# A change to a kernel

A Trainium2 kernel in Tile for eight cores. Each change is traced through the code before it is run; then its result is given, and at the end why.

## The inputs

From the reference program:

~~~python
D_MODEL = 1024
BATCH = 1
SEQ = 512
DEPTH = 2
N_MIXERS = 2
PLE_DIM = 256
ATT_HEADS = 16
ATT_HEAD_DIM = 64
ATT_WIDTH = ATT_HEADS * ATT_HEAD_DIM
QUERY_BLOCK = 128
REC_HEADS = 8
REC_KEY_DIM = 128
REC_VAL_DIM = 128
REC_WIDTH = REC_HEADS * REC_KEY_DIM
REC_VWIDTH = REC_HEADS * REC_VAL_DIM
CHUNK = 64
N_ATT_LAYERS = (DEPTH + 1) // 2
N_REC_LAYERS = DEPTH // 2
EPS = 1e-6
DEPTH_2 = 1
HEAD_DIM = 64
N_HEADS_A = 8
N_HEADS_B = 8
WIDTH_A = N_HEADS_A * HEAD_DIM
WIDTH_B = N_HEADS_B * HEAD_DIM
ROPE_DIM = HEAD_DIM // 4
ROPE_THETA = 500000.0
IDX_HEADS = 8
IDX_DIM = 64
TOPK_MAX = 256
BLOCK_Q = 128
D_FF = 4 * D_MODEL
IN_SPLITS = (WIDTH_A, WIDTH_A, WIDTH_A,
             WIDTH_B, WIDTH_B, WIDTH_B,
             IDX_HEADS * IDX_DIM, IDX_DIM,
             IDX_HEADS,
             D_MODEL, D_MODEL)
IN_COLS = sum(IN_SPLITS)
_drawn_inputs = setup_float32
def setup_float32(seed=0):
    out = dict(first_inputs(seed))
    for name, value in second_inputs(seed + 1).items():
        if name != "x":
            out[name + "_2"] = value
    return out
def setup_float32(seed=0):
    import zlib
    import numpy as np
    out = dict(_drawn_inputs(seed))
    spreads = {}
    factors = {'b_ada_2': 4.807, 'g_post_mix_2': 3.677, 'g_pre_ffn_2': 3.712, 'g_post_ffn_2': 3.82}
    for name, (base, spread) in spreads.items():
        noise = np.random.default_rng([zlib.crc32(name.encode()), seed]).standard_normal(out[name].shape)
        drawn = base * np.exp(spread * noise) if base else spread * noise
        out[name] = __import__('jax').numpy.asarray(drawn.astype(out[name].dtype))
    for name, factor in factors.items():
        out[name] = (out[name] * factor).astype(out[name].dtype)
    return out
def setup_inputs():
    return {k: jnp.asarray(v).astype(jnp.bfloat16) for k, v in setup_float32(0).items()}
~~~

## The kernel

This version passes the check below. Parts that the changes do not touch are left out, as marked.

~~~python
import math
import numpy as np
import ml_dtypes
import concourse.bass as bass
from concourse import mybir
BF = mybir.dt.bfloat16
F32 = mybir.dt.float32
H16 = mybir.dt.float16
ALU = mybir.AluOpType
ACT = mybir.ActivationFunctionType
AX = mybir.AxisListType
ALL = ("core_a", "core_b", "hbm")
# ... lines 13 to 24 left out
def host_consts():
# ... lines 26 to 32 left out
    blocks["strict01"] = (p < f) * 1.0
# ... lines 34 to 83 left out
class Coll:
    def __init__(self, tc, shared, sems):
        self.ctx = tc.collective(replica_groups=GROUPS, shared_outs=shared, sems=sems)
        self.cc = self.ctx.__enter__()
        self.i = 0
    def send(self, dst, src, repeat=None, rearrange=None, acquire=None):
        sem = self.cc.sems[self.i]
        self.i += 1
        kw = {"repeat": repeat} if repeat else {"rearrange": rearrange}
        inc = self.cc.remote_dma_broadcast_einops(dst, src, remote_sem=sem, **kw)
        return (sem, inc, [dst if acquire is None else acquire])
    def close(self, waits):
        for sem, inc, acq in waits:
            self.cc.wait_inc(sem, inc, acquire=acq)
        self.ctx.__exit__(None, None, None)
class Kern:
# ... lines 100 to 113 left out
    def bank(self, b, shape=(128, 512), dt=F32):
        return self.ps.tile(list(shape), dt, name=self.nm(f"b{b}"), tag=f"b{b}")
    def tmp(self, shape, dt, tag, bufs=None):
        return self.tp.tile(list(shape), dt, name=self.nm(tag), tag=tag, bufs=bufs)
    def act_t(self, shape, dt, name, tag=None):
        return self.ap.tile(list(shape), dt, name=self.nm(name), tag=tag or name)
# ... lines 120 to 155 left out
    def warm(self, n, bank=7):
        t = self.bank(bank)
        for _ in range(n):
            self.nc.tensor.matmul(t[:], lhsT=self.C["ident"], rhs=self.t16[:, 0:512], start=True, stop=True)
    def rstd_of(self, cols, bank, extra=None):
# ... lines 161 to 188 left out
    def norm_T_dg(self, u16, r, banks, name):
        nc = self.nc
        dg = self.tmp([128, 128], H16, "dg")
        nc.vector.tensor_scalar(dg[:], self.C["ident"], r[:], None, ALU.mult)
        uT = self.act_t([128, 8, 64], H16, name, tag="uT")
        for h in range(2):
            pt = self.bank(banks[h], (128, 4, 64))
            for j in range(4):
                nc.tensor.matmul(pt[:, j], lhsT=u16[:, j * 128:(j + 1) * 128], rhs=dg[:, h * 64:(h + 1) * 64], start=True, stop=True)
            if h == 0:
                nc.vector.tensor_copy(uT[:, 0:4, :], pt[:])
            else:
                e = nc.scalar.copy(uT[:, 4:8, :], pt[:])
        return uT, e
    def start(self):
# ... lines 204 to 215 left out
        nc.scalar.preload_act_table_set("natural_log_exp_and_others")
        for a in range(1, 4):
            self.ld(self.xf[:, a], xv[:, a])
        self.C = {k: self.t16[:, o:o + w] for k, (o, w) in off.items()}
# ... lines 220 to 239 left out
    def norm0(self):
# ... lines 241 to 254 left out
        def dg_mm(a):
            dg = self.tmp([128, 128], H16, "dg")
            nc.vector.tensor_scalar(dg[:], self.C["ident"], r[:, a:a + 1], None, ALU.mult)
# ... lines 258 to 262 left out
        def rst(a):
            c = slice(a, a + 1)
# ... lines 265 to 291 left out
    def softmax_front(self, S, n, last=None):
        nc = self.nc
        nm = self.tmp([128, 1], F32, "nmax", bufs=4)
        nc.vector.tensor_reduce(nm[:], S[:, 0:n], AX.X, ALU.max, negate=True)
        P = self.tmp([128, 512], H16, "P", bufs=3)
        den = self.tmp([128, 1], F32, "den", bufs=4)
        nc.scalar.activation(P[:, 0:n], S[:, 0:n], ACT.Exp, bias=nm[:], accum_out=den[:])
        return P, den
    def softmax_mid(self, P, den, nb, bank):
        nc = self.nc
        rden = self.tmp([128, 1], F32, "rden", bufs=4)
        nc.vector.reciprocal(rden[:], den[:])
        dg = self.tmp([128, 128], H16, "dg")
        nc.vector.tensor_scalar(dg[:], self.C["ident"], rden[:], None, ALU.mult)
        pt = self.bank(bank, (128, 4, 128))
        for kb in range(nb):
            nc.tensor.matmul(pt[:, kb, :], lhsT=P[:, kb * 128:(kb + 1) * 128], rhs=dg[:], start=True, stop=True)
        return pt
    def softmax_evac(self, pt, nb, on_act=True):
        PT = self.tmp([128, 4, 128], H16, "PT", bufs=3)
        if on_act:
            self.nc.scalar.copy(PT[:, 0:nb, :], pt[:, 0:nb, :])
        else:
            self.nc.vector.tensor_copy(PT[:, 0:nb, :], pt[:, 0:nb, :])
        return PT
    def plain_T(self, src16, bank, name, tag):
        nc = self.nc
        pt = self.bank(bank, (128, 4, 2, 64), H16)
        for j in range(4):
            nc.tensor.transpose(pt[:, j], src16[:, j * 128:(j + 1) * 128], self.C["ident"])
        hT = self.act_t([128, 8, 64], H16, name, tag=tag)
        nc.vector.tensor_copy(hT[:, 0:4, :], pt[:, :, 0, :])
        nc.scalar.copy(hT[:, 4:8, :], pt[:, :, 1, :])
# ... lines 325 to 331 left out
    def ple_pre(self, pn, w, b1, b2):
# ... lines 333 to 335 left out
        pt = self.bank(b1, (128, 2, 64), H16)
        for k in range(2):
            nc.tensor.transpose(pt[:, k, :], ph[:, k * 128:(k + 1) * 128], self.C["ident"][0:64, 0:64])
        pT = self.tmp([128, 2, 64], H16, "pT", bufs=1)
        nc.vector.tensor_copy(pT[:], pt[:])
        ps = self.bank(b2)
        self.pairs(ps, lambda k: pT[:, k, :], lambda k, h: w[:, k, h * 512:(h + 1) * 512], range(2))
        pp = self.act_t([128, 512], F32, "pp")
        nc.scalar.mul(pp[:], ps[:], 0.5)
        return pp
    def post(self, yT, wo, wg, gpost, pp, h, hTp, gpre, name, mid=None, mid2=None):
# ... lines 347 to 350 left out
        py = self.bank(1)
# ... lines 352 to 358 left out
        for e in range(2):
            sl = slice(e * 256, e * 256 + 256)
            nc.vector.tensor_tensor(t16[:, sl], py[:, sl], gpost[:, sl], ALU.mult)
            pt = self.bank(2 + e, (128, 2, 2, 64), H16)
            for j in range(2):
                nc.tensor.transpose(pt[:, j], t16[:, (2 * e + j) * 128:(2 * e + j + 1) * 128], self.C["ident"])
            pts.append(pt)
# ... lines 366 to 369 left out
        nc.scalar.copy(hT[:, :, 2:4, :], pts[1][:].rearrange("p j h t -> p h j t"))
# ... lines 371 to 376 left out
        nc.scalar.copy(hg[:], ph[:])
# ... lines 378 to 389 left out
        S = [slice(0, 256), slice(256, 512)]
        for e in range(2):
            self.stt(pre[:, S[e]], pg[:, S[e]], r[:], hg[:, S[e]], ALU.mult, ALU.add)
            nc.scalar.activation(th[:, S[e]], pre[:, S[e]], ACT.Tanh, scale=0.5)
        for e in range(2):
            self.stt(t2[:, S[e]], th[:, S[e]], 1.0, pp[:, S[e]], ALU.add, ALU.mult)
        for e in range(2):
            nc.vector.tensor_tensor(h2[:, S[e]], h1[:, S[e]], t2[:, S[e]], ALU.add)
            s = self.tmp([128, 1], F32, "ss2", bufs=4)
            self.sumsq(h2[:, S[e]], s[:])
            sss.append(s[:])
        for e in range(2):
            if gpre is not None:
                nc.vector.tensor_tensor(u16[:, S[e]], h2[:, S[e]], gpre[:, S[e]], ALU.mult)
            else:
                nc.vector.tensor_copy(u16[:, S[e]], h2[:, S[e]])
# ... lines 406 to 409 left out
    def fox(self, U):
        nc, C = self.nc, self.C
        w = self.w0
        pf, pq, pk, pv, pg = self.bank(0), self.bank(1), self.bank(2), self.bank(4, (128, 4, 128)), self.bank(3)
        self.proj_T(U, lambda k: self.w0f[:, k, :], pf, 2)
        self.proj_T(U, lambda k: w[:, 0, k, :], pq)
# ... lines 416 to 420 left out
        nc.scalar.activation(a[:], a[:], ACT.Exp, scale=-1.0)
        nc.scalar.activation(a[:], a[:], ACT.Ln, bias=1.0)
        qz = self.qz
        nc.scalar.mul(qz[0][0:64, :], pq[0:64, :], 0.125)
        cs = self.tmp([2, 512], F32, "g2", bufs=1)
        nc.vector.tensor_tensor_scan(cs[:], m[:], a[:], 0.0, ALU.add, ALU.subtract)
        nc.scalar.mul(qz[1][64:128, :], pq[64:128, :], 0.125)
        kT = self.act_t([128, 512], H16, "kT")
        nc.scalar.copy(kT[:], pk[:])
# ... lines 430 to 432 left out
        nc.scalar.preload_act_table_set("exp_and_others")
        units = [(i, hd) for i in (3, 2, 1, 0) for hd in range(2)]
        Sb = [5, 6, 1, 2]
        Ss, fr, pt, PT = {}, {}, {}, {}
        def emit_S(t):
            i, hd = units[t]
            n = (i + 1) * 128
            S = Ss[t] = self.bank(Sb[t % 4])
            nc.tensor.matmul(S[:, 0:n], lhsT=qz[hd][:, i * 128:n], rhs=kT[:, 0:n], start=True, stop=False)
            nc.tensor.matmul(S[:, i * 128:n], lhsT=C["ident"], rhs=C["diagneg"], start=False, stop=False)
            nc.tensor.matmul(S[:, 0:n], lhsT=C["negsel"][:, hd * 128:(hd + 1) * 128], rhs=caug[:, 0:n], start=False, stop=True)
# ... lines 444 to 446 left out
        vN = self.act_t([128, 4, 128], H16, "vN")
        gs = self.act_t([128, 512], F32, "gs")
        po = [None, None]
        for t in range(11):
            if t < 8:
                fr[t] = self.softmax_front(Ss[t], (units[t][0] + 1) * 128)
            if 0 <= t - 1 < 8:
                pt[t - 1] = self.softmax_mid(*fr[t - 1], units[t - 1][0] + 1, (7, 0)[t % 2])
            if t == 2:
                nc.vector.tensor_copy(vN[:], pv[:])
            if 3 <= t + 3 < 8 and t + 3 > 2:
                emit_S(t + 3)
            if 0 <= t - 2 < 8:
                PT[t - 2] = self.softmax_evac(pt[t - 2], units[t - 2][0] + 1, on_act=(t % 2 == 1))
            if t < 4:
                self.proj_T(U, lambda k: w[:, 3, k, :], pg, ks=[2 * t, 2 * t + 1])
            if t == 4:
                th = self.tmp([128, 512], F32, "th", bufs=2)
                nc.scalar.activation(th[:], pg[:], ACT.Tanh, scale=0.5)
                self.stt(gs[:], th[:], 1.0, pg[:], ALU.add, ALU.mult)
            if t >= 3:
# ... lines 468 to 474 left out
                for kb in range(i + 1):
                    nc.tensor.matmul(po[i // 2][b:b + 64, o:o + 128], lhsT=vN[:, kb, b:b + 64], rhs=PT[t - 3][:, kb, :], start=(kb == 0), stop=(kb == i))
        return po, gs
    def hgrn(self, U):
        nc, C = self.nc, self.C
        w = self.w1
        pf, pq, pg, pi = self.bank(0), self.bank(1), self.bank(2), self.bank(3, (128, 4, 128))
        lo, hi = range(4), range(4, 8)
        wj = lambda j: (lambda k: w[:, j, k, :])
        self.proj_T(U, wj(1), pf, ks=lo)
        self.proj_T(U, wj(0), pq, ks=lo)
        self.proj_T(U, wj(1), pf, ks=hi)
        self.proj_T(U, wj(0), pq, ks=hi)
        self.proj_N(U, wj(2), pi)
        self.proj_T(U, wj(3), pg)
        H = [slice(0, 256), slice(256, 512)]
# ... lines 491 to 505 left out
        A, V = nc.scalar, nc.vector
        for e in range(2):
            A.activation(ef[:, H[e]], pf[:, H[e]], ACT.Exp, scale=-1.0)
            V.tensor_scalar(ef[:, H[e]], ef[:, H[e]], E40, None, ALU.min)
        for e in range(2):
            A.activation(l1[:, H[e]], ef[:, H[e]], ACT.Ln, scale=self.lb1[:], bias=1.0)
            A.activation(l2[:, H[e]], ef[:, H[e]], ACT.Ln, bias=1.0)
        dr = self.tmp([128, 7], F32, "dr", bufs=1)
        D = self.tmp([128, 7], F32, "D", bufs=1)
        for e in range(2):
            V.tensor_tensor_scan(Bf[:, H[e]], l1[:, H[e]], l2[:, H[e]], 0.0 if e == 0 else Bf[:, 255:256], ALU.add, ALU.subtract)
            a = slice(4 * e, 4 * e + 4)
            V.tensor_tensor(d[:, a], B[:, a], B[:, a, 31:32].broadcast_to([128, 4, 64]), ALU.subtract)
            A.activation(sg[:, H[e]], l2[:, H[e]], ACT.Exp, scale=-1.0)
            nc.gpsimd.tensor_scalar(kk[:, H[e]], sg[:, H[e]], self.nlb[:], self.plb[:], ALU.mult, ALU.add)
        for e in range(2):
            A.activation(em[:, H[e]], df[:, H[e]], ACT.Exp, scale=-1.0)
            A.activation(ep[:, H[e]], df[:, H[e]], ACT.Exp)
        V.tensor_tensor(dr[:], B[:, 1:8, 31], B[:, 0:7, 31], ALU.subtract)
        A.activation(D[:], dr[:], ACT.Exp)
        A.copy(iN[:], pi[:])
        eg = self.tmp([128, 512], F32, "g0", bufs=1)
        A.activation(eg[:], pg[:], ACT.Exp, scale=-1.0)
# ... lines 529 to 536 left out
        def kd_t(e):
            self.stt(kd[:, H[e]], em[:, H[e]], E80, kk[:, H[e]], ALU.min, ALU.mult)
# ... lines 539 to 541 left out
        def qd_s(e):
            self.stt(qd[:, H[e]], ep[:, H[e]], E80, pq[:, H[e]], ALU.min, ALU.mult)
# ... lines 544 to 551 left out
        def state(c):
            z = pz[c % 2][:, c // 2, :]
            t = self.tmp([128, 128], F32, "T")
            if c == 0:
                V.tensor_copy(t[:], z)
# ... lines 557 to 562 left out
        V.tensor_copy(kN[:, 0:2, :], pts[0][:])
        zz(range(4))
        kd_t(1)
        A.copy(kN[:, 2:4, :], pts[1][:])
# ... lines 567 to 569 left out
        V.tensor_scalar(eg[:], eg[:], E40, None, ALU.min)
        def mask(e, q):
            b = q * 64
            V.tensor_tensor(sT[b:b + 64, 2 * e:2 * e + 2, q, :], psc[e][b:b + 64, :, q, :], C["causT"][b:b + 64].unsqueeze(1).broadcast_to([64, 2, 64]), ALU.mult)
# ... lines 574 to 579 left out
        for c in range(7):
# ... lines 581 to 584 left out
            if c == 3:
                A.activation(eg[:], eg[:], ACT.Exp, scale=-1.0)
# ... lines 587 to 590 left out
            if c == 5:
                A.activation(o2[:, H[0]], pos[0][:].rearrange("p a b -> p (a b)"), ACT.Square)
            if c == 6:
                pm[0] = self.bank(5, (128, 256))
                nc.tensor.matmul(pm[0][:], lhsT=C["ones128"], rhs=o2[:, H[0]], start=True, stop=True)
# ... lines 596 to 602 left out
        V.tensor_tensor(og[:, H[0]], gs[:, H[0]], pos[0][:].rearrange("p a b -> p (a b)"), ALU.mult)
        A.activation(o2[:, H[1]], pos[1][:].rearrange("p a b -> p (a b)"), ACT.Square)
        pm[1] = self.bank(6, (128, 256))
        nc.tensor.matmul(pm[1][:], lhsT=C["ones128"], rhs=o2[:, H[1]], start=True, stop=True)
        self.warm(7, 2)
        A.activation(rs[0][:], rs[0][:], ACT.Exp, scale=-0.5)
        V.tensor_tensor(og[:, H[1]], gs[:, H[1]], pos[1][:].rearrange("p a b -> p (a b)"), ALU.mult)
        A.activation(rs[1][:], pm[1][:], ACT.Ln, bias=self.eps[:])
        A.activation(rs[1][:], rs[1][:], ACT.Exp, scale=-0.5)
        for e in range(2):
            last = V.tensor_tensor(y[:, H[e]], rs[e][:], og[:, H[e]], ALU.mult)
# ... lines 614 to 629 left out
    def ada_act(self):
        nc = self.nc
        th = self.const([128, 8], F32, "cth")
        nc.scalar.activation(th[:], self.cT[:], ACT.Tanh, scale=0.5)
# ... lines 634 to 640 left out
        nc.scalar.activation(tl[:], dl[:], ACT.Tanh, scale=0.5)
# ... lines 642 to 671 left out
    def ada_bc(self, banks):
        nc, pss = self.nc, []
        self.gbc = []
        for v, b in zip(self.gav, banks):
            ps = self.bank(b)
            for k in range(8):
                h, jj = k // 4, k % 4
                nc.tensor.matmul(ps[h * 64:(h + 1) * 64, jj * 128:(jj + 1) * 128], lhsT=v[:, k:k + 1].broadcast_to([128, 64]), rhs=self.C["ident"], start=True, stop=True)
# ... lines 680 to 686 left out
    def norm_mod_T(self, u16, r, G, sh, banks, name, pos=range(8)):
        nc = self.nc
        dg = self.tmp([128, 128], H16, "dg")
        nc.vector.tensor_scalar(dg[:], self.C["ident"], r[:], None, ALU.mult)
# ... lines 691 to 695 left out
        for k in (0, 1, 4, 5):
            nc.vector.tensor_scalar(uT[:, pos[k], :], pts[0][:, k % 4, k // 4, :], G[:, k:k + 1], sh[:, k:k + 1], ALU.mult, ALU.add)
        for k in (2, 3, 6, 7):
            e = nc.scalar.activation(uT[:, pos[k], :], pts[1][:, k % 4 - 2, k // 4, :], ACT.Identity, bias=sh[:, k:k + 1], scale=G[:, k:k + 1])
        return uT, e
    def rope(self, eng, src, out, n, m, tag):
        rn = self.rope_n[0:n]
        sh = [n, m, 8]
        cosb = rn[:, 0:8].unsqueeze(1).broadcast_to(sh)
        sinb = rn[:, 8:16].unsqueeze(1).broadcast_to(sh)
        x1, x2 = src[:, :, 0:8], src[:, :, 8:16]
        tt = [self.tmp(sh, F32, f"{tag}{j}", bufs=1) for j in range(4)]
        eng.tensor_tensor(tt[0][:], x1, cosb, ALU.mult)
        eng.tensor_tensor(tt[1][:], x2, sinb, ALU.mult)
        eng.tensor_tensor(tt[2][:], x2, cosb, ALU.mult)
        eng.tensor_tensor(tt[3][:], x1, sinb, ALU.mult)
        eng.tensor_tensor(out[:, :, 0:8], tt[0][:], tt[1][:], ALU.subtract)
        eng.tensor_tensor(out[:, :, 8:16], tt[2][:], tt[3][:], ALU.add)
    def indexer(self, uT, c, wqk):
        nc, C = self.nc, self.C
        A, V, P = nc.scalar, nc.vector, nc.tensor
        w = self.w2i
        pk, pw = self.bank(1, (64, 64)), self.bank(3, (128, 4))
        pq = [self.bank(2, (64, 4, 64)), self.bank(5, (64, 4, 64))]
        KO = (0, 1, 4, 5, 2, 3, 6, 7)
        for n, k in enumerate(KO):
            P.matmul(pk[:], lhsT=uT[:, k, :], rhs=w[:, k, 512:576], start=(n == 0), stop=(n == 7))
        def pqm(e, ks):
            for k in ks:
                P.matmul(pq[e][:].rearrange("p h d -> p (h d)"), lhsT=uT[:, k, :], rhs=w[:, k, e * 256:e * 256 + 256], start=(k == 0), stop=(k == 7))
        pqm(0, range(8))
        pqm(1, range(4))
        kq = self.act_t([64, 1, 64], H16, "kq")
        kf = self.tmp([64, 1, 16], F32, "kf", bufs=1)
        V.tensor_copy(kf[:, 0, :], pk[:, 0:16])
        V.tensor_copy(kq[:, 0, :], pk[:])
        self.rope(V, kf, kq, 64, 1, "ka")
        ptk = self.bank(0, (64, 64), H16)
        P.transpose(ptk[:], kq[:, 0, :], C["ident"][0:64, 0:64])
        pqm(1, range(4, 8))
        wv = w[:, :, 576:584].rearrange("p k (m e) -> p k e m", e=2)
        for e in range(2):
            for k in range(8):
                P.matmul(pw[e * 64:(e + 1) * 64, :], lhsT=uT[:, k, :], rhs=wv[:, k, e, :], start=(k == 0), stop=(k == 7))
        qk = self.act_t([64, 8, 64], H16, "qk")
        kTo = self.act_t([64, 64], H16, "kTo")
        qfs = [self.tmp([64, 4, 16], F32, f"qf{e}", bufs=1) for e in range(2)]
# ... lines 743 to 763 stand in the diff
        for m in range(4):
            V.tensor_scalar(wd[:, m], C["j64"].unsqueeze(1).broadcast_to([128, 2, 64]), wi[:, m:m + 1], None, ALU.mult)
        self.ada_bc_out(1)
        akq = self.act_t([128, 8, 64], H16, "akq", tag="kT")
        qfA = self.tmp([128, 8, 16], F32, "qfA", bufs=1)
        A.copy(akq[:], pA[:].rearrange("p (h d) -> p h d", h=8))
        A.copy(qfA[:], pA[:].rearrange("p (h d) -> p h d", h=8)[:, :, 0:16])
        self.rope(nc.gpsimd, qfA, akq, 128, 8, "rA")
        return qkT, wd, wk, ev, akq
    def scores(self, qkT, wd, bproj, at):
        nc = self.nc
        R = self.act_t([128, 4, 512], H16, "relR")
        kiT = self.kiT
        for m in range(4):
            ps = self.bank((0, 7, 2, 3)[m])
            nc.tensor.matmul(ps[:], lhsT=qkT[:, 2 * m:2 * m + 2, :], rhs=kiT[:].rearrange("p r f -> p (r f)"), start=True, stop=True)
            if m % 2:
                nc.scalar.activation(R[:, m, :], ps[:], ACT.Relu)
            else:
                nc.vector.tensor_scalar(R[:, m, :], ps[:], 0.0, None, ALU.max)
        bproj(range(4))
        raw, pis = self.bank(1), self.bank(4)
        for o in (raw, pis):
            for m in range(4):
                nc.tensor.matmul(o[:], lhsT=wd[:, m].rearrange("p a b -> p (a b)"), rhs=R[:, m, :], start=(m == 0), stop=(m == 3 and o is raw))
        nc.tensor.matmul(pis[:], lhsT=self.identb[:], rhs=self.caus[:], start=False, stop=True)
        bproj(range(4, 8))
        at()
        isc = self.act_t([128, 512], F32, "isc", tag="gs")
        nc.scalar.copy(isc[:], pis[:])
        mx = self.tmp([128, 1], F32, "mx", bufs=1)
        mn = self.tmp([128, 1], F32, "mn", bufs=1)
        nc.vector.tensor_reduce(mx[:], raw[:], AX.X, ALU.max)
        nc.vector.tensor_reduce(mn[:], raw[:], AX.X, ALU.min)
        rng = self.tmp([128, 1], F32, "rng", bufs=1)
        nc.vector.tensor_tensor(rng[:], mx[:], mn[:], ALU.subtract)
        tab = self.tmp([128, 5 * ROUNDS], F32, "tktab2", bufs=1)
        nc.vector.tensor_scalar(tab[:], self.tk[:, 4:4 + 5 * ROUNDS], rng[:], None, ALU.mult)
        return isc, mn, tab
    def select(self, isc, lo, tab, bg, bank):
        nc = self.nc
        V = nc.vector
        sgn, tgt = self.tk[:, 0:2], self.tk[:, 2:4]
        j1 = self.tmp([128, 512], BF, "junk", bufs=1)
        j2 = self.tmp([128, 512], BF, "junk2", bufs=1)
        base = self.tmp([128, 2], F32, "tkbase", bufs=2)
        thr = self.tmp([128, 2], F32, "thr", bufs=2)
        self.stt(thr[:], sgn, lo[:], tab[:, 0:2], ALU.mult, ALU.add)
        pj = None
        for r in range(ROUNDS):
# ... lines 814 to 821 left out
            V.tensor_scalar(j1[:], isc[:], thr[:, 0:1], 0.0, ALU.is_ge, ALU.add, accum_out=cnt[:, 0:1])
            fl = self.tmp([128, 2], BF, "fl", bufs=2)
            V.tensor_tensor(fl[:], cnt[:], tgt, ALU.is_ge)
# ... lines 825 to 833 left out
        mask = self.act_t([64, 512], H16, "mask")
        V.tensor_scalar(mask[:], isc[0:64, :], nlo[0:64, :], NEG, ALU.is_lt, ALU.mult)
        return mask
    def build(self):
# ... lines 838 to 840 left out
        C = self.C
        G = nc.gpsimd
# ... lines 843 to 849 left out
        self.kiT = self.const([64, 8, 64], H16, "kiT")
# ... lines 851 to 866 left out
        G.memset(self.eps[:], 1e-6)
        for t in self.qz:
            G.memset(t[:], 0.0)
        G.memset(self.caug[:], 0.0)
        yT = self.act_t([128, 8, 64], H16, "yT", tag="yTa")
        c = Coll(tc, [yT[:]], 1)
        G.memset(self.sT[:], 0.0)
        G.memset(self.modmine[:], 0.0)
        x16 = self.tmp([128, 512], H16, "u16", bufs=1)
        nc.gpsimd.tensor_copy(x16[:], self.xs[:])
        nc.gpsimd.tensor_copy(self.identb[:], C["ident"])
        po, gs = self.fox(U0)
        y = self.act_t([128, 512], H16, "y", tag="y")
        for e in (1, 0):
            ev = self.stt(y[:, e * 256:(e + 1) * 256], po[e][:], 0.5, gs[:, e * 256:(e + 1) * 256], ALU.mult, ALU.mult)
        c.close([c.send(yT[:], y[:].rearrange("p (s f) -> p s f", s=8), rearrange="R p S f -> S p R f")])
        self.warm(2)
        hT0 = self.plain_T(x16, 1, "hT0", "hT0")
        self.warm(3)
        pp0 = self.ple_pre(pn0, wpr0, 5, 0)
        self.gate(ev)
        self.w1 = wp.tile([128, 4, 8, 128], BF, name="w1", tag="w1")
        wr = ins["rec_w_in"][0].rearrange("(k p) c -> p k c", p=128)
        gpre1 = self.bc_rows(ins["norm_pre"][1], "gpre", tag="gpre")
        for j in (1, 0, 2, 3):
            self.ld(self.w1[:, j], wr[:, :, bass.ds(pid * 128 + j * 1024, 128)])
        wgA = wp.tile([128, 8, 1024], BF, name="wgA", tag="wC")
        w2 = ins["w_in_2"][0].rearrange("(k p) c -> p k c", p=128)
        for s in range(4):
            self.ld(wgA[:, 2 * s:2 * s + 2, :], w2[:, 2 * s:2 * s + 2, 3656:4680])
# ... lines 897 to 899 left out
        def mid0():
            self.modm = self.ada_mm(6)
            self.warm(2, 7)
        h, u16, r = self.post(yT, wo0, wg0, gpost0, pp0, self.xs, hT0, gpre1, "hS1", mid0, lambda: self.warm(2, 7))
        nc.scalar.preload_act_table_set("natural_log_exp_and_others")
        uT, ev = self.norm_T_dg(u16, r, (0, 6), "uT1")
        c.close([c.send(U1v[:, 0:4], uT[:, 0:4], repeat="R p k t -> S p k R t"), c.send(U1v[:, 4:8], uT[:, 4:8], repeat="R p k t -> S p k R t")])
        self.gate(ev)
        pn1, wpr1 = self.ple_load(1)
        gpost1 = self.bc_rows(ins["norm_post"][1], "gpost", tag="gpost")
        wg1 = self.load_full(ins["ple_w_gate"][1], "wg1", "wB")
        wo1 = self.load_full(ins["rec_w_out"][0], "wo1", "wA")
        h16 = self.tmp([128, 512], H16, "t16", bufs=1)
        nc.vector.tensor_copy(h16[:], h[:])
        mine = self.modmine
        nc.vector.tensor_tensor(mine[:, 0:6], self.modm[:], self.bT[:], ALU.add)
        hT1 = self.plain_T(h16, 4, "hT1", "hT0")
        self.warm(4)
        allm = self.const([128, 8, 8], F32, "modall")
        c = Coll(tc, [allm[:]], 1)
        c.close([c.send(allm[:], mine[:], repeat="R p f -> S p R f")])
        yT = self.act_t([128, 8, 64], H16, "yT", tag="yTb")
        c = Coll(tc, [yT[:]], 1)
        y, ev = self.hgrn(U1)
        c.close([c.send(yT[:], y[:].rearrange("p (s f) -> p s f", s=8), rearrange="R p S f -> S p R f")])
        pp1 = self.ple_pre(pn1, wpr1, 0, 3)
        self.gate(ev)
        nc.scalar.preload_act_table_set("exp_and_others")
        self.w2i = wp.tile([128, 8, 584], BF, name="w2i", tag="w0")
        for s in range(2):
            self.ld(self.w2i[:, 4 * s:4 * s + 4, :], w2[:, 4 * s:4 * s + 4, 3072:3656])
        self.rope_n = self.const([128, 16], F32, "ropen_t")
        self.caus = self.const([128, 512], BF, "caus_t")
        for e in range(2):
            self.ld(self.rope_n[e * 64:(e + 1) * 64, :], self.dram_tabs[0][bass.ds(pid * 64, 64), :])
            self.ld(self.caus[e * 64:(e + 1) * 64, :], self.dram_tabs[2][bass.ds(pid * 64, 64), :])
        self.tk = self.const([128, 4 + 5 * ROUNDS], F32, "tk")
        self.ld(self.tk[:], self.dram_tabs[3][:, :])
        wqk = wp.tile([128, 8, 1024], BF, name="w2qk", tag="wD")
        for s in range(4):
            self.ld(wqk[:, 2 * s:2 * s + 2, :], w2[:, 2 * s:2 * s + 2, 0:1024])
        w2h = self.w2h = self.act_t([128, 8, 4, 64], BF, "w2h", tag="U1")
        for n, o in enumerate((2048, 1536, 1024, 2560)):
            self.ld(w2h[:, :, n], w2[:, :, bass.ds(pid * 64 + o, 64)])
        self.ada_finish(allm)
        self.j01_t = self.const([128, 128], BF, "j01")
        nc.vector.tensor_scalar(self.j01_t[:], self.jf, 1024.0, None, ALU.mult)
        self.j01 = self.j01_t[:]
        U2, U2v = self.open_ag("U0")
# ... lines 949 to 955 stand in the diff
        w_a = c.send(U2v, uT[:], repeat="R p k t -> S p k R t")
        self.ada_bc_out(0)
        qkT, wd, wk, ev, akq = self.indexer(uT, c, wqk)
        c.close([w_a, wk])
        self.gate(ev)
        wgB = wp.tile([128, 8, 1024], BF, name="wgB", tag="wD")
        for s in range(4):
            self.ld(wgB[:, 2 * s:2 * s + 2, :], w2[:, 2 * s:2 * s + 2, 4680:5704])
        wup = wp.tile([128, 8, 1024], BF, name="wup", tag="wB")
        for b, nme in enumerate(("w_up_a_2", "w_up_b_2")):
            for s in range(2):
                self.ld(wup[b * 64:(b + 1) * 64, s * 4:s * 4 + 4, :], ins[nme][0].rearrange("(k p) c -> p k c", p=64)[:, s * 4:s * 4 + 4, :])
        wo2 = self.load_full(ins["w_out_2"][0], "wo2", "wA")
        kTall = wp.tile([64, 8, 512], H16, name="kTall", tag="wproj2")
        vall = wp.tile([128, 8, 4, 64], H16, name="vall", tag="wproj")
        ckv = Coll(tc, [kTall[:], vall[:]], 2)
        rounds = self.background(U2, uT, wgA, wgB, akq, ckv, kTall, vall)
        isc, lo, tab = self.scores(qkT, wd, self.s2["bproj"], self.s2["at"])
        mask = self.select(isc, lo, tab, lambda r: rounds[r](), 3)
        yTA = self.act_t([64, 8, 64], H16, "yTA")
        thA, thB = self.sel_attn(mask, vall, kTall, yTA)
        yTB = self.s2["yTB"]
        self.gate(self.y_ev)
        ff1 = wp.tile([128, 8, 512], BF, name="ff1", tag="w0")
        for s in range(4):
            self.ld(ff1[:, 2 * s:2 * s + 2, :], ins["w_ff1_2"][0].rearrange("(k p) c -> p k c", p=128)[:, 2 * s:2 * s + 2, :])
        ff2 = wp.tile([128, 4, 1024], BF, name="ff2", tag="w1")
        for s in range(4):
            self.ld(ff2[:, s:s + 1, :], ins["w_ff2_2"][0].rearrange("(k p) c -> p k c", p=128)[:, s:s + 1, :])
        U3, U3v = self.open_ag("U1")
        c = Coll(tc, [U3v], 2)
        u16, x2, r = self.post2(yTA, yTB, wup, wo2, h, thA, thB)
        self.warm(2)
        uT, ev = self.norm_mod_T(u16, r, self.G2, self.sh2, (0, 6), "uT3", (0, 1, 4, 5, 2, 3, 6, 7))
        c.close([c.send(U3v[:, 4 * e:4 * e + 4], uT[:, 4 * e:4 * e + 4], repeat="R p k t -> S p k R t") for e in range(2)])
        self.warm(7)
        recv = wp.tile([128, 2, 8, 256], BF, name="recv", tag="wD")
        c = Coll(tc, [recv[:, 0], recv[:, 1]], 2)
        self.ffn(U3, ff1, ff2, recv, c, x2)
    def background(self, U, uT, wgA, wgB, akq, ckv, kTall, vall):
        nc, C, W, tc = self.nc, self.C, self.w2h, self.tc
        st = self.s2 = {}
        A, V, P, G = nc.scalar, nc.vector, nc.tensor, nc.gpsimd
        kB, qB = self.qz[0][0:64], self.qz[1][0:64]
        kTA = self.act_t([64, 8, 64], H16, "qk")
        vN = self.act_t([128, 4, 128], H16, "vN")
        sps = [self.act_t([128, 512], H16, f"sp{kb}") for kb in range(4)]
        ez = [self.tmp([128, 512], F32, ("yn", "th", "yn", "th")[kb], bufs=2) for kb in range(4)]
        y = self.act_t([128, 512], H16, "y", tag="y")
        yTB = st["yTB"] = self.act_t([128, 8, 64], H16, "yTB", tag="yTa")
        nn = [512, 384, 256, 128]
        zb = [(0, 0), (7, 0), (2, 0), (7, 384)]
        def gate_mm(key, bank, w, a):
            if a == 0:
                st[key] = self.bank(bank)
            self.pairs(st[key], lambda k: uT[:, k, :], lambda k, hh: w[:, k, hh * 512:(hh + 1) * 512], range(2 * a, 2 * a + 2), first=(a == 0), last=(a == 3))
        def bproj(ks):
            if ks[0] == 0:
                st["pB"] = self.bank(5)
            for k in ks:
                P.matmul(st["pB"][:], lhsT=W[:, k, 0:2, :].rearrange("p a b -> p (a b)"), rhs=U[:, k, :], start=(k == 0), stop=(k == 7))
        def at():
            pt = st["pT"] = self.bank(6, (64, 8, 128), H16)
            for j in range(8):
                P.transpose(pt[:, j, :], akq[:, j, :], C["ident"])
        def v_half(e):
            if e == 0:
                st["pv"] = self.bank(4, (128, 4, 128))
            for j in (2 * e, 2 * e + 1):
                for k in range(8):
                    P.matmul(st["pv"][:, j, :], lhsT=U[:, k, j * 128:(j + 1) * 128], rhs=W[:, k, 2:4, :].rearrange("p a b -> p (a b)"), start=(k == 0), stop=(k == 7))
        def ex(kb):
            A.activation(ez[kb][:, 0:nn[kb]], st["z", kb], ACT.Exp)
            G.tensor_scalar(ez[kb][:, 0:nn[kb]], ez[kb][:, 0:nn[kb]], E40, None, ALU.min)
        def ln(kb):
# ... lines 1031 to 1037 stand in the diff
            P.matmul(out[:, 0:128], lhsT=C["ident"], rhs=C["diagnegT"], start=False, stop=False)
            P.matmul(out[:, 0:n], lhsT=C["trineg"], rhs=sps[kb][:, 0:n], start=False, stop=(kb == 3))
            for k2 in range(kb + 1, 4):
                P.matmul(out[:, (k2 - kb) * 128:n], lhsT=C["negones"], rhs=sps[k2][:, 0:nn[k2]], start=False, stop=(k2 == 3))
        def S(us):
            for u in us:
                s = st["S", u] = self.bank((1, 5, 2, 7)[u])
                for e in range(2):
                    P.matmul(s[e * 64:(e + 1) * 64, :], lhsT=st["qaT"][:, 2 * u + e, :], rhs=kTall[:, 2 * u + e, :], start=True, stop=False)
        def r0():
            A.copy(kB, st["pB"][0:64, :])
            A.mul(qB, st["pB"][64:128, :], 0.125)
            v_half(0)
            banks = {b: self.bank(b) for b in (0, 7, 2)}
            for kb in (3, 2, 1, 0):
                b, o = zb[kb]
                st["z", kb] = banks[b][:, o:o + nn[kb]]
                P.matmul(st["z", kb], lhsT=kB[:, kb * 128:(kb + 1) * 128], rhs=qB[:, kb * 128:512], start=True, stop=True)
        def r1():
            ex(3)
            ex(2)
            A.copy(kTA[:], st["pT"][:, :, 64:128])
            st["w1"] = ckv.send(kTall[:].rearrange("p h (r t) -> p h r t", r=8), kTA[:], repeat="R p h t -> S p h R t")
            v_half(1)
# ... lines 1062 to 1097 stand in the diff
        A, V, P = nc.scalar, nc.vector, nc.tensor
        vN, y, at23 = st["vN"], st["y"], st["at23"]
        fr, pt, PT = {}, {}, {}
# ... lines 1101 to 1157 stand in the diff
        nc = self.nc
        pa, pb = self.bank(0), self.bank(1)
        for p0, po, yy in ((0, pa, yTA), (64, pb, yTB)):
            for k in range(8):
                for hh in range(2):
                    nc.tensor.matmul(po[hh * 64:(hh + 1) * 64, :], lhsT=yy[p0:p0 + 64, k, :], rhs=wup[p0:p0 + 64, k, hh * 512:(hh + 1) * 512], start=(k == 0), stop=(k == 7))
        t1 = self.tmp([128, 512], F32, "pre", bufs=1)
        t2 = self.tmp([128, 512], F32, "t2", bufs=1)
        m16 = self.tmp([128, 512], H16, "t16", bufs=1)
        mT = self.act_t([128, 2, 4, 64], H16, "mT", tag="hT")
        self.stt(t1[:], thA[:], 1.0, pa[:], ALU.add, ALU.mult)
        for e in range(2):
            sl = slice(e * 256, e * 256 + 256)
            self.stt(t2[:, sl], thB[:, sl], 1.0, pb[:, sl], ALU.add, ALU.mult)
            nc.vector.tensor_tensor(m16[:, sl], t1[:, sl], t2[:, sl], ALU.add)
            pt = self.bank(2 + e, (128, 2, 2, 64), H16)
            for j in range(2):
                nc.tensor.transpose(pt[:, j], m16[:, (2 * e + j) * 128:(2 * e + j + 1) * 128], self.C["ident"])
            nc.scalar.mul(mT[:, :, 2 * e:2 * e + 2, :], pt[:].rearrange("p j h t -> p h j t"), 0.5)
        mTf = mT[:].rearrange("p h j t -> p (h j) t")
        py = self.bank(4)
        self.pairs(py, lambda k: mTf[:, k, :], lambda k, hh: wo2[:, k, hh * 512:(hh + 1) * 512], [0, 1, 4, 5, 2, 3, 6, 7])
        ss = self.tmp([128, 1], F32, "ss")
        self.sumsq(py[:], ss[:])
        t = self.tmp([128, 512], F32, "yn", bufs=2)
        nc.vector.tensor_tensor(t[:], py[:], self.gbc[0][:], ALU.mult)
        r = self.rstd_of([ss[:]], 5)
        x2 = self.act_t([128, 512], F32, "x2", tag="hS1")
        u16 = self.tmp([128, 512], H16, "u16", bufs=1)
        sss = []
        for e in range(2):
            sl = slice(e * 256, e * 256 + 256)
            self.stt(x2[:, sl], t[:, sl], r[:], h[:, sl], ALU.mult, ALU.add)
            s = self.tmp([128, 1], F32, "ss2", bufs=4)
            self.sumsq(x2[:, sl], s[:])
            nc.vector.tensor_copy(u16[:, sl], x2[:, sl])
            sss.append(s[:])
        return u16, x2, self.rstd_of(sss, 5)
    def ffn(self, U, ff1, ff2, recv, c, x2):
        nc = self.nc
        a2 = self.act_t([128, 4, 512], BF, "a2", tag="relR")
        phs = [self.bank(b) for b in (0, 1, 2, 3)]
        for m in range(4):
            for n, k in enumerate((0, 1, 4, 5)):
                nc.tensor.matmul(phs[m][:], lhsT=ff1[:, k, m * 128:(m + 1) * 128], rhs=U[:, n, :], start=(n == 0), stop=False)
        for m in range(4):
            for n, k in enumerate((2, 3, 6, 7)):
# ... lines 1205 to 1225 left out
        for n in range(8):
# ... lines 1227 to 1230 left out
            else:
                nc.scalar.copy(part[:, e, r8:r8 + 2, :], pfs[n][:])
            if n % 4 == 3:
                wts.append(c.send(recv[:, e], part[:, e], rearrange="R p S f -> S p R f"))
        c.close(wts)
# ... lines 1236 to 1239 left out
        for e in range(2):
            sl = slice(e * 256, e * 256 + 256)
            ps = self.bank(e, (128, 256))
            if e == 1:
                self.warm(6, 3)
# ... lines 1245 to 1253 left out
        for e in range(2):
            sl = slice(e * 256, e * 256 + 256)
            self.stt(o[:, e], t[:, sl], rr[:], x2[:, sl], ALU.mult, ALU.add)
            wts.append(c.send(oall[:, e], o[:, e], repeat="R p f -> S p R f"))
        c.close(wts)
# ... lines 1259 to 1262 left out
~~~

## The check

Each version is built for the chip and then run in the instruction-level simulator with its race detector on. The run must end, and the outputs must be finite and agree with the reference within bounds. A version can fail by a data race, a semaphore race, a deadlock, NaN or inf, wrong values, a read of memory that it has not written, or a refusal by the build. The simulator fills memory that was never written with NaN and refuses most reads of bytes that still belong to an earlier tile. Tile gives a tile its slot at its first write; tiles of one tag take their slots in the order in which the code first writes them, while other ready work may be reordered; a deadlock over slots is found when the kernel is built.

## Change 1, to the kernel above

~~~diff
--- before.py
+++ after.py
@@ -743,21 +743,24 @@
         pA = self.bank(6)
         def pam(ks):
             self.pairs(pA, lambda k: uT[:, k, :], lambda k, hh: wqk[:, k, hh * 512:(hh + 1) * 512], ks, first=(ks[0] == 0), last=(ks[-1] == 7))
-        pam([0, 1, 2, 3])
         qkT = self.act_t([64, 8, 64], H16, "qkT")
-        for e in range(2):
-            hs = slice(4 * e, 4 * e + 4)
-            V.tensor_copy(qfs[e][:], pq[e][:, :, 0:16])
-            A.copy(qk[:, hs], pq[e][:])
-            if e == 0:
-                ev = A.copy(kTo[:], ptk[:])
-                wk = c.send(self.kiT[:], kTo[:], repeat="R p f -> S p R f")
-            self.rope(V, qfs[e], qk[:, hs], 64, 4, "rp")
+        H = [slice(0, 4), slice(4, 8)]
+        V.tensor_copy(qfs[0][:], pq[0][:, :, 0:16])
+        A.copy(qk[:, H[0]], pq[0][:])
+        ev = A.copy(kTo[:], ptk[:])
+        wk = c.send(self.kiT[:], kTo[:], repeat="R p f -> S p R f")
+        self.rope(V, qfs[0], qk[:, H[0]], 64, 4, "rp")
+        V.tensor_copy(qfs[1][:], pq[1][:, :, 0:16])
+        A.copy(qk[:, H[1]], pq[1][:])
+        pam([0, 1])
+        for e in range(2):
             pt = self.bank((1, 2)[e], (64, 4, 64), H16)
             for j in range(4):
                 P.transpose(pt[:, j, :], qk[:, 4 * e + j, :], C["ident"][0:64, 0:64])
-            A.copy(qkT[:, hs], pt[:])
-            pam([4 + 2 * e, 5 + 2 * e])
+            A.copy(qkT[:, H[e]], pt[:])
+            pam([2, 3] if e == 0 else [4, 5, 6, 7])
+            if e == 0:
+                self.rope(V, qfs[1], qk[:, H[1]], 64, 4, "rp")
         wi = self.tmp([128, 4], F32, "wi", bufs=1)
         V.tensor_copy(wi[:], pw[:])
         wd = self.act_t([128, 4, 2, 64], H16, "wd")
@@ -949,7 +952,7 @@
         c = Coll(tc, [U2v, self.kiT[:]], 2)
         def mid1():
             self.gps = self.ada_bc((3, 7))
-            self.warm(5, 2)
+            self.warm(9, 2)
         h, u16, r = self.post(yT, wo1, wg1, gpost1, pp1, h, hT1, None, "hS2", mid1, lambda: self.warm(4, 4))
         uT, ev = self.norm_mod_T(u16, r, self.G1, self.sh1, (0, 6), "uT2")
         nc.scalar.preload_act_table_set("natural_log_exp_and_others")
@@ -1031,7 +1034,7 @@
             A.activation(ez[kb][:, 0:nn[kb]], ez[kb][:, 0:nn[kb]], ACT.Ln, bias=1.0)
         def sp(kb):
             V.tensor_tensor(sps[kb][:, 0:nn[kb]], ez[kb][:, 0:nn[kb]], st["z", kb], ALU.max)
-            G.tensor_tensor(sps[kb][:, 0:128], sps[kb][:, 0:128], C["strict01"], ALU.mult)
+            (G if kb > 1 else V).tensor_tensor(sps[kb][:, 0:128], sps[kb][:, 0:128], C["strict01"], ALU.mult)
         def Aw(kb, out):
             n = nn[kb]
             P.matmul(out[:, 0:n], lhsT=kB[:, kb * 128:(kb + 1) * 128], rhs=qB[:, kb * 128:512], start=True, stop=False)
@@ -1062,36 +1065,48 @@
         def r2():
             ex(1)
             ex(0)
-            self.warm(3, 1)
+            gate_mm("gA", 1, wgA, 0)
         def r3():
             ln(3)
             ln(2)
             st["qaT"] = self.act_t([64, 8, 64], H16, "qkT")
             A.mul(st["qaT"][:], st["pT"][:, :, 0:64], 0.125)
-            self.warm(4, 1)
+            gate_mm("gA", 1, wgA, 1)
+            gate_mm("gA", 1, wgA, 2)
         def r4():
             sp(3)
             ln(1)
             ln(0)
             sp(2)
-            self.warm(4, 1)
+            gate_mm("gA", 1, wgA, 3)
+            sem, inc, acq = st["w1"]
+            ckv.cc.wait_inc(sem, inc, acquire=acq)
+            S((1,))
+            self.warm(2, 6)
         def r5():
             A.copy(vN[:], st["pv"][:])
             w2 = ckv.send(vall[:], vN[:, :, 0:64], repeat="R p j f -> S p R j f")
-            ckv.close([st["w1"], w2])
+            ckv.close([w2])
             st["cB"] = Coll(tc, [yTB[64:128]], 1)
             sp(1)
-            S((0, 1))
+            A.copy(thA[:], st["gA"][:])
+            S((2,))
             a23 = st["a23"] = self.bank(6)
             Aw(2, a23[:, 0:256])
             Aw(3, a23[:, 256:384])
+            S((0,))
+            self.warm(1, 4)
         def r6():
-            S((2, 3))
+            S((3,))
             st["at23"] = self.tmp([128, 512], H16, "att", bufs=3)
+            st["at1"] = self.tmp([128, 512], H16, "att", bufs=3)
             A.activation(st["at23"][:, 0:384], st["a23"][:, 0:384], ACT.Exp)
-            st["a1"] = self.bank(4)
-            Aw(1, st["a1"])
-        st.update(vN=vN, y=y, nn=nn, bproj=bproj, at=at, sp=sp, Aw=Aw, gA=lambda a: gate_mm("gApsum", 4, wgA, a), gB=lambda a: gate_mm("gBpsum", 6, wgB, a))
+            a1 = self.bank(4)
+            Aw(1, a1)
+            A.activation(st["at1"][:, 0:384], a1[:, 0:384], ACT.Exp)
+            self.warm(1, 6)
+        thA = self.act_t([128, 512], F32, "thA", tag="pp")
+        st.update(thA=thA, vN=vN, y=y, nn=nn, bproj=bproj, at=at, sp=sp, Aw=Aw, gB=lambda a: gate_mm("gBpsum", 6, wgB, a))
         return [r0, r1, r2, r3, r4, r5, r6]
     def sel_attn(self, mask, vall, kTall, yTA):
         nc, C, st = self.nc, self.C, self.s2
@@ -1101,57 +1116,51 @@
         for u in range(4):
             for e in range(2):
                 P.matmul(st["S", u][e * 64:(e + 1) * 64, :], lhsT=C["ident"][0:64, 0:64], rhs=mask[:], start=False, stop=True)
-        at1 = self.tmp([128, 512], H16, "att", bufs=3)
+        at1 = st["at1"]
         at0 = self.tmp([128, 512], H16, "att", bufs=3)
-        A.activation(at1[:, 0:384], st["a1"][:, 0:384], ACT.Exp)
         st["sp"](0)
-        fr[0] = self.softmax_front(st["S", 0], 512)
-        fr[1] = self.softmax_front(st["S", 1], 512)
+        for u in range(3):
+            fr[u] = self.softmax_front(st["S", u], 512)
         a0 = self.bank(0)
         st["Aw"](0, a0)
         sb = (1, 5, 2, 7)
         pt[0] = self.softmax_mid(*fr[0], 4, sb[0])
-        fr[2] = self.softmax_front(st["S", 2], 512)
+        fr[3] = self.softmax_front(st["S", 3], 512)
+        st["gB"](0)
+        pt[1] = self.softmax_mid(*fr[1], 4, sb[1])
         A.activation(at0[:], a0[:], ACT.Exp)
         PT[0] = self.softmax_evac(pt[0], 4, on_act=False)
-        pt[1] = self.softmax_mid(*fr[1], 4, sb[1])
-        st["gB"](0)
-        fr[3] = self.softmax_front(st["S", 3], 512)
         po = self.bank(3)
         poa = po[0:64, :].rearrange("p (h t) -> p h t", h=8)
         def pv(u):
             for e in range(2):
                 for kb in range(4):
                     P.matmul(poa[:, 2 * u + e, :], lhsT=vall[:, 2 * u + e, kb, :], rhs=PT[u][:, kb, e * 64:(e + 1) * 64], start=(kb == 0), stop=(kb == 3))
+        pt[2] = self.softmax_mid(*fr[2], 4, sb[2])
         P.matmul(po[64:128, :], lhsT=vN[:, 0, 64:128], rhs=at0[:], start=True, stop=False)
         P.matmul(po[64:128, 128:512], lhsT=vN[:, 1, 64:128], rhs=at1[:, 0:384], start=False, stop=False)
         P.matmul(po[64:128, 256:512], lhsT=vN[:, 2, 64:128], rhs=at23[:, 0:256], start=False, stop=False)
         P.matmul(po[64:128, 384:512], lhsT=vN[:, 3, 64:128], rhs=at23[:, 256:384], start=False, stop=True)
-        PT[1] = self.softmax_evac(pt[1], 4, on_act=False)
+        PT[1] = self.softmax_evac(pt[1], 4, on_act=True)
         A.copy(y[64:128, :], po[64:128, :])
         cB = st["cB"]
         cB.close([cB.send(self.s2["yTB"][64:128], y[64:128].rearrange("p (s f) -> p s f", s=8), rearrange="R p S f -> S p R f")])
-        pt[2] = self.softmax_mid(*fr[2], 4, sb[2])
+        pt[3] = self.softmax_mid(*fr[3], 4, sb[3])
+        PT[2] = self.softmax_evac(pt[2], 4, on_act=False)
         st["gB"](1)
-        pt[3] = self.softmax_mid(*fr[3], 4, sb[3])
-        st["gB"](2)
-        PT[2] = self.softmax_evac(pt[2], 4, on_act=True)
-        st["gB"](3)
         pv(0)
         pv(1)
-        st["gA"](0)
-        st["gA"](1)
         PT[3] = self.tmp([128, 4, 128], H16, "PT", bufs=3)
-        V.tensor_copy(PT[3][:], pt[3][:])
+        A.copy(PT[3][:], pt[3][:])
+        A.preload_act_table_set("exp_and_others")
         pv(2)
         pv(3)
-        A.preload_act_table_set("exp_and_others")
-        st["gA"](2)
-        st["gA"](3)
-        thA = self.act_t([128, 512], F32, "thA", tag="pp")
+        st["gB"](2)
+        st["gB"](3)
+        thA = st["thA"]
         thB = self.act_t([128, 512], F32, "thB", tag="hg")
         self.y_ev = V.tensor_copy(yTA[:], poa[:])
-        A.activation(thA[:], st["gApsum"][:], ACT.Tanh, scale=0.5)
+        A.activation(thA[:], thA[:], ACT.Tanh, scale=0.5)
         A.activation(thB[:], st["gBpsum"][:], ACT.Tanh, scale=0.5)
         return thA, thB
     def post2(self, yTA, yTB, wup, wo2, h, thA, thB):
~~~

### Trace

1. The diff in order.
 - Indexer: the single two-half loop is partly unrolled. `pam` slices become [0,1], [2,3], [4..7]. It touches `qk`, `qfs`, `qkT`, `rp*` temporaries and banks 1, 2, 5, 6.
 - `mid1`: `warm(5, 2)` becomes `warm(9, 2)`, bank 2.
 - `sp`: the strict01 multiply moves to the Vector engine for kb 0 and 1.
 - r2 to r4: warms on bank 1 become `gate_mm("gA", 1, ...)`. r4 waits for `st["w1"]`, issues `S((1,))` into bank 5, and warms bank 6.
 - r5: `close([w2])`, copy of gA into `thA` (tag pp), S2 into bank 2, S0 into bank 1, warm on bank 4.
 - r6: S3 into bank 7, `at1` (tag att), local `a1` in bank 4, warm on bank 6.
 - `sel_attn`: three fronts first, mids and evacuations reordered, gB spread out, gA removed, `thA` taken from `st`, Tanh in place.

2. Indexer data flow. Is any half of `qk` transposed before its rope? H[0] is copied, then `self.rope(V, qfs[0], ...)`, and transposed at e = 0. H[1] is copied before the loop; its rope is written at the end of trip e = 0, and the transposes `qk[:, 4 * e + j, :]` with heads 4..7 come at e = 1. The writer of rotated columns therefore precedes each reader. The `rp0..3` temporaries have one slot each, and the first rope's reads precede the second rope's writes in program order.

3. Indexer banks. Trip 0 takes bank 1, whose `pk` was read by the `kf` and `kq` copies earlier. Trip 1 takes bank 2, whose `pq[0]` was read by the `qfs[0]` and `qk[:, H[0]]` copies before the loop. `pq[1]` in bank 5 is read before `pB` takes that tag. `pam` runs k = 0,1 (first true), 2,3 (both false), then 4..7 (last true): eight slices, one start, one stop. `hs` is gone, and no printed later line uses it. `ev` and `wk` are still set before they are returned.

4. `warm(9, 2)` allocates one bank-2 tile and writes it nine times with start=True, reading only constants. Only the count differs.

5. Does the Vector multiply in `sp` break a rule? Both inputs, `sps[kb]` and `C["strict01"]`, are full 128-partition SBUF tiles, so they start in the same quadrant, the case the Trainium skill's Vector engine page calls safe. The output is the same in-place `sps` slice, and the preceding max is a tracked write to it. `st["z", kb]` stays the only PSUM input of the max.

6. gA in bank 1. The earlier tenant is `raw`, read by the two reductions in `scores` before `select` starts. r2 creates the tile at a = 0 with k = 0,1; r3 adds k = 2..5; r4 adds k = 6,7 with last. Does another writer enter bank 1 in between? The old bank-1 warms are deleted, `select` is handed bank 3, r4's warm is on bank 6 and S1 goes to bank 5. The group stays whole. The Trainium skill's PSUM page says a second first_mm in the same bank and quadrant would make the next add overwrite; there is none here. `wgA` was loaded long before and `uT` is still held by the later gB reads.

7. `thA`. The tile has tag pp; `pp1` is read inside the second `post`, which ends before `background`. r5 does `A.copy(thA[:], st["gA"][:])`, and the name is bound before any round is called. `sel_attn` reads the same tile and applies Tanh with scale 0.5 in place: the values of the old direct Tanh, kept in fp32. Then S0 takes bank 1, after the copy.

8. The early wait. r1 sends `kTall` on sems[0]. r4 does `ckv.cc.wait_inc(sem, inc, acquire=acq)` with acq naming the `kTall` view, then S1 reads `kTall[:, 2 * u + e, :]`. So the arrival precedes the read. r5 sends w2 on sems[1] and closes with only that wait, so each semaphore is waited once for its own increment. Could cores block one another? Every core sends w1 in r1 before it waits in r4, so no core's w1 depends on a peer's w2. The body of `wait_inc` is not printed; its use is the same call that `close` makes. `vall` is first read by `pv`, after the close.

9. S banks. S1 in 5: `pB` was read by both r0 copies. S2 in 2: z for kb 2 was read by `sp(2)` in r4. S0 in 1: step 7. S3 in 7: this bank holds z for kb 1 and kb 3, read by `sp(1)` in r5 and `sp(3)` in r4. `qaT` was written in r3. Each bank is then untouched until the mask matmul with stop=True.

10. The small warms. r4's bank 6 follows `pT`, last read by the r3 `A.mul`; `a23` follows it. r5's bank 4 follows `pv`, read by the `vN` copy at the top of r5; `a1` follows it. r6's bank 6 follows the Exp of `a23`; gB follows it. No reader of the older tile is written after the newer one.

11. att has three slots: `at23`, `at1`, `at0`, first written in that order. `a1` is written in columns 0:384 (nn[1] = 384) and read over 0:384 only. `Aw(1)` uses sps 1, 2, 3, and `sp(1)` ran in r5.

12. Could P (three slots) lock? Fronts 0, 1, 2 fill it; the fourth front needs P0 free. Its reader, `softmax_mid(*fr[0], ...)`, is written before `fr[3]`, and needs only `den` 0 and bank 1, free once front 0 has read S0. Ahead of it on the tensor queue are the masks and `Aw(0)`, which needs `sp(0)` on Vector and Pool-free inputs; none waits for front 3. nmax, den and rden have four slots each for four units.

13. PT (three slots): PT0, PT1, PT2, then PT3, whose slot needs PT0's reads by `pv(0)`. `pv(0)` and `pv(1)` are written before the PT3 copy. On the Scalar queue the order front 3, at0, PT1, y, PT3 is met by tensor work written earlier in each case. `at0` waits for bank 0, whose z0 was read by `sp(0)`.

14. gB in bank 6 runs a = 0, 1, 2, 3 with foreign matmuls only in banks 1, 5, 2, 7, 3. thB reads after a = 3. `po` in bank 3 keeps its two partition halves, and the y copy still follows the stop matmul. Later `post2` reads `thA` and `thB` after their Tanh.

15. Space: no new tag and no enlarged shape appears; `at1` and `thA` use existing tags, so no sum is needed.

16. Weighing: every moved tile has its old tenant's last read printed before the new first write, and every slot-limited tag frees in program order. The riskiest new access is S1's read of `kTall` inside the still open collective; `ckv.cc.wait_inc(sem, inc, acquire=acq)` right before it closes it. The unseen part is how the collective treats a wait in its middle. The forecast is that the check will be passed.

Verdict before the run: it passes the check (chance of passing: 82 in 100).

### Result

The version passed the check.

## Why change 1 passed

A near version failed with a data race:

~~~text
concourse.bass_interp.WorkerRaceCondition: Worker process crashed during simulation: 4 (exit code 1), 5 (exit code 1), 7 (exit code 1)
Worker 4 raised bass_rust.RaceCondition: Multi-core race on kTall_1414: prior op issued by core 4, current op issued by core 3 (detected on core 3)
READ(kTall_1414) without proper synchronization with prior op WRITE(kTall_1414) that updates collective_7_88 to 2, but this READ only waited on collective_7_88 >= 0.
[cut]
~~~

From that version to this one:

~~~diff
--- before.py
+++ after.py
@@ -1080,4 +1080,6 @@
             sp(2)
             gate_mm("gA", 1, wgA, 3)
+            sem, inc, acq = st["w1"]
+            ckv.cc.wait_inc(sem, inc, acquire=acq)
             S((1,))
             self.warm(2, 6)
@@ -1085,5 +1087,5 @@
             A.copy(vN[:], st["pv"][:])
             w2 = ckv.send(vall[:], vN[:, :, 0:64], repeat="R p j f -> S p R j f")
-            ckv.close([st["w1"], w2])
+            ckv.close([w2])
             st["cB"] = Coll(tc, [yTB[64:128]], 1)
             sp(1)
~~~

The riskiest place is `S((1,))` in r4. Its matmul reads `kTall[:, 2 * u + e, :]`, bytes that the other cores push with the `ckv.send(kTall...)` of r1.

Two lines just above it protect the read: `sem, inc, acq = st["w1"]` and `ckv.cc.wait_inc(sem, inc, acquire=acq)`. By the settled rule for collectives, the call runs nothing by itself. It declares the coming count, and this core's later accesses to the buffers named in `acquire=` wait for it. `acq` names the `kTall` view, so S1, written after the call, waits.

The near version shows what happens without them. There the first declaration was `ckv.close([st["w1"], w2])` in r5, after S1 had been written. Its message names the pair of a write and a read of `kTall_1414`, where the write takes `collective_7_88` to 2 and the READ "only waited on collective_7_88 >= 0". The message prints no instruction, but S1's matmul is the only read of `kTall` written before that close. The two versions differ only in where w1 is waited for.

`ckv.close([w2])` then leaves w1 declared once, and `vall` is first read by `pv`, after that close. The rest holds because, in the changed lines, each reused bank's last reader is written before its next tenant. The pass settles nothing about a chip.

The trace in hindsight. The forecast was right, and step 8 decided it by the right line. Step 12 is false in "Pool-free inputs": `ex` clamps `ez` with `G.tensor_scalar`, and `Aw(0)` also reads `sps[2]` and `sps[3]`, whose strict01 multiply runs on Pool. The conclusion stands, since none of that waits for front 3. Step 14's list "only in banks 1, 5, 2, 7, 3" is one bank too long, though it misses none: `pt[0]` in bank 1 is written before `st["gB"](0)`, so between the gB slices the other matmuls are in 5, 2, 7 and 3. Step 16's doubt about a wait in the middle of a collective is closed by the settled rule and this pass; step 8 rested on the unprinted body of `wait_inc`.

To carry over. When a read of a buffer filled by other cores is moved earlier, check that the `wait_inc` naming that buffer in `acquire=` is written before the read. A later `close` does not cover it.
